# A change to a kernel

A Trainium2 kernel in Tile for eight cores. Each change is traced through the code before it is run; then its result is given, and at the end why.

## The inputs

From the reference program:

~~~python
D_MODEL = 1024
BATCH = 1
SEQ = 128
DEPTH = 2
DEC_BATCH = 1
DEC_SEQ = 256
PAST_LEN = 128
GRID_W = 64
HEAD_DIM = 64
N_Q_HEADS = 8
N_KV_HEADS = 2
Q_PER_KV = N_Q_HEADS // N_KV_HEADS
Q_W = N_Q_HEADS * HEAD_DIM
KV_W = N_KV_HEADS * HEAD_DIM
CONV_CH = D_MODEL // 2
CONV_K = 31
CONV_PAD = CONV_K // 2
MIX_WIDTH = Q_W + CONV_CH
IN_COLS = Q_W + 2 * KV_W + 2 * CONV_CH
AXIS_PAIRS = HEAD_DIM // 4
ROPE_THETA = 10000.0
Q_BLOCK = 128
N_EXPERTS = 16
N_GROUPS = 4
EXPERTS_PER_GROUP = N_EXPERTS // N_GROUPS
TOP_K = 2
D_FF_EXPERT = 512
EPS = 1e-6
kernel_name = 'hybrid_diffusion_attn_conformer_moe_step'
_drawn_inputs = setup_float32
def setup_float32(seed: int = 0) -> dict:
    key = jax.random.key(0)
    ks = jax.random.split(key, 24)
    f32 = jnp.float32
    nrm = lambda k, shape, s: jax.random.normal(k, shape, f32) * s
    return {
        'x_prompt': nrm(ks[0], (BATCH, SEQ, D_MODEL), 1.0),
        'x_sample': nrm(ks[1], (DEC_BATCH, DEC_SEQ, D_MODEL), 1.0),
        'cache_k': nrm(ks[2], (DEC_BATCH, DEPTH, PAST_LEN, N_KV_HEADS, HEAD_DIM), 1.0),
        'cache_v': nrm(ks[3], (DEC_BATCH, DEPTH, PAST_LEN, N_KV_HEADS, HEAD_DIM), 1.0),
        'c': nrm(ks[4], (DEC_BATCH, D_MODEL), 1.0),
        'c_ctx': nrm(ks[5], (D_MODEL,), 1.0),
        'w_mod': nrm(ks[6], (DEPTH, D_MODEL, 6 * D_MODEL), 0.5 * D_MODEL ** -0.5),
        'b_mod': nrm(ks[7], (DEPTH, 6 * D_MODEL), 0.02),
        'norm1_g': 1.0 + nrm(ks[8], (DEPTH, D_MODEL), 0.02),
        'norm2_g': 1.0 + nrm(ks[9], (DEPTH, D_MODEL), 0.02),
        'w_in': nrm(ks[10], (DEPTH, D_MODEL, IN_COLS), D_MODEL ** -0.5),
        'q_norm_g': 1.0 + nrm(ks[11], (DEPTH, HEAD_DIM), 0.02),
        'k_norm_g': 1.0 + nrm(ks[12], (DEPTH, HEAD_DIM), 0.02),
        'conv_dw_w': nrm(ks[13], (DEPTH, CONV_K, CONV_CH), CONV_K ** -0.5),
        'conv_dw_b': nrm(ks[14], (DEPTH, CONV_CH), 0.02),
        'conv_ln_g': 1.0 + nrm(ks[15], (DEPTH, CONV_CH), 0.02),
        'conv_ln_b': nrm(ks[16], (DEPTH, CONV_CH), 0.02),
        'w_out': nrm(ks[17], (DEPTH, MIX_WIDTH, D_MODEL), MIX_WIDTH ** -0.5),
        'w_router': nrm(ks[18], (D_MODEL, N_EXPERTS), D_MODEL ** -0.5),
        'b_router': nrm(ks[19], (N_EXPERTS,), 0.01),
        'w_gate': nrm(ks[20], (DEPTH, N_EXPERTS, D_MODEL, D_FF_EXPERT), D_MODEL ** -0.5),
        'w_up': nrm(ks[21], (DEPTH, N_EXPERTS, D_MODEL, D_FF_EXPERT), D_MODEL ** -0.5),
        'w_down': nrm(ks[22], (DEPTH, N_EXPERTS, D_FF_EXPERT, D_MODEL), D_FF_EXPERT ** -0.5),
    }
def setup_float32(seed=0):
    import zlib
    import numpy as np
    out = dict(_drawn_inputs(seed))
    spreads = {}
    factors = {'norm1_g': 2.955,
     'q_norm_g': 8.0,
     'k_norm_g': 3.035,
     'conv_dw_b': 3.196,
     'conv_ln_g': 6.242,
     'conv_ln_b': 5.532,
     'cache_k': 8.0,
     'cache_v': 8.0}
    for name, (base, spread) in spreads.items():
        noise = np.random.default_rng([zlib.crc32(name.encode()), seed]).standard_normal(out[name].shape)
        drawn = base * np.exp(spread * noise) if base else spread * noise
        out[name] = __import__('jax').numpy.asarray(drawn.astype(out[name].dtype))
    for name, factor in factors.items():
        out[name] = (out[name] * factor).astype(out[name].dtype)
    return out
def setup_inputs():
    return {k: jnp.asarray(v).astype(jnp.bfloat16) for k, v in setup_float32(0).items()}
~~~

## The kernel

This version passes the check below. Parts that the changes do not touch are left out, as marked.

~~~python
import numpy as np
import concourse.bass as bass
from concourse import mybir
ALL = ("core_a", "core_b", "hbm")
F32 = mybir.dt.float32
BF = mybir.dt.bfloat16
FP = mybir.dt.float16
ALU = mybir.AluOpType
ACT = mybir.ActivationFunctionType
AX = mybir.AxisListType
GROUPS = [list(range(8))]
EPS = 1e-6
SYNC = mybir.DependencyInfo(mybir.DependencyClass.Sync, mybir.DependencyReason.DATA)
def input_shard_spec():
    return {
# ... lines 16 to 19 left out
        "w_mod": (None, ALL, None),
        "cache_k": (None, None, None, "core_a", None),
        "cache_v": (None, None, None, "core_a", None),
        "conv_dw_w": (None, None, ALL),
        "conv_dw_b": (None, ALL),
        "w_gate": (None, ALL, None, None),
        "w_up": (None, ALL, None, None),
        "w_down": (None, ALL, None, None),
    }
def _rope_tables():
# ... lines 30 to 33 left out
    c = np.stack([cos, cos], axis=2).reshape(256, 64).T
    s = np.stack([-sin, sin], axis=2).reshape(256, 64).T
# ... lines 36 to 47 left out
class Stream:
    pass
def kernel(tc, ins, outs):
    nc = tc.nc
    V, S, P, T = nc.vector, nc.scalar, nc.gpsimd, nc.tensor
    rope_dram = nc.inline_tensor(_rope_tables(), name="rope_tab")
    identb_dram = nc.inline_tensor(np.eye(128).astype(mybir.dt.np(BF)), name="identb_tab")
    mats_dram = nc.inline_tensor(np.stack([_perm(), _blockones()], axis=1).astype(mybir.dt.np(BF)), name="mats_tab")
    ORDER = {mybir.EngineType.PE, mybir.EngineType.Activation, mybir.EngineType.DVE, mybir.EngineType.SP}
    with (
        tc.sbuf_pool(name="const", bufs=1) as cp,
        tc.sbuf_pool(name="wts", bufs=1) as wp,
        tc.sbuf_pool(name="w2", bufs=2) as wp2,
        tc.sbuf_pool(name="act", bufs=1) as ap,
        tc.sbuf_pool(name="act2", bufs=2) as ap2,
        tc.psum_pool(name="psS", bufs=5) as ppS,
        tc.psum_pool(name="psP", bufs=3) as ppP,
        tc.manual_schedule(engines=ORDER),
# ... lines 66 to 71 stand in the diff
            for prev, c in reversed(chain):
                left -= c
                if left < 0:
                    if throttle:
# ... lines 76 to 87 stand in the diff
        load_wmod(0, ((0, 1), (1, 2)))
        vm_in = cp.tile([128, 128], BF, name="vm_in")
        S.dma_start(out=vm_in[0:96, :], in_=ins["b_mod"][:, :].rearrange("l (q p) -> (l q) p", p=128))
        S.dma_start(out=vm_in[96:112, :], in_=ins["norm1_g"][:, :].rearrange("l (k p) -> (l k) p", p=128))
        S.dma_start(out=vm_in[112:128, :], in_=ins["norm2_g"][:, :].rearrange("l (k p) -> (l k) p", p=128))
        identb = cp.tile([128, 128], BF, name="identb")
        nc.sync.dma_start(out=identb[:], in_=identb_dram[:, :])
        xin = cp.tile([48, 1024], BF, name="xin")
        nc.sync.dma_start(out=xin[0:32, :], in_=ins["x_sample"][0])
        nc.sync.dma_start(out=xin[32:48, :], in_=ins["x_prompt"][0])
        pid = nc.sync.partition_id()
        own = pid // 4
        oth = 1 - own
        wqkv, wab, wout, wgu, wdn = [None, None], [None, None], [None, None], [None, None], [None, None]
        def load_win(l):
            w = wqkv[l] = wp2.tile([128, 8, 320], BF, name="wqkv", tag="wqkv")
            wi = ins["w_in"][l]
            for dst, src in ((0, pid * 64), (64, 512 + own * 64), (128, 640 + own * 64),
                             (192, 640 + oth * 64), (256, 512 + oth * 64)):
# ... lines 107 to 135 stand in the diff
        rope = cp.tile([128, 2, 256], F32, name="rope")
        cwin = cp.tile([16, 2, 128], BF, name="cwin")
        P.memset(cwin[:], 0.0)
        ck = cp.tile([128, 2, 64], BF, name="ck")
        cv = cp.tile([128, 2, 64], BF, name="cv")
        wr = cp.tile([128, 8, 16], BF, name="wr")
        br_bf = cp.tile([32, 16], BF, name="br_bf")
        load_win(0)
        wload(mats[:], mats_dram[:, :, :], 0.28)
        for h in range(2):
# ... lines 146 to 164 stand in the diff
        P.memset(lnones[:], 1.0 / 512.0)
        epsc = cp.tile([128, 1], F32, name="epsc")
        P.memset(epsc[:], EPS)
        onec = cp.tile([128, 1], F32, name="onec")
        P.memset(onec[:], 1.0)
        def tile(pool, s, shape, dt, name):
            n = name + s.name
            return pool.tile(shape, dt, name=n, tag=n)
        def gather(dst, src, stream):
            with tc.collective(replica_groups=GROUPS, shared_outs=[dst], sems=1, stream=stream) as cc:
                inc = cc.remote_dma_broadcast_einops(dst, src, remote_sem=cc.sems[0], repeat="R p f -> S p R f")
                cc.wait_inc(cc.sems[0], inc, acquire=[dst])
        def alltoall(dst, src, stream, pattern="R p S f -> S p R f"):
            with tc.collective(replica_groups=GROUPS, shared_outs=[dst], sems=1, stream=stream) as cc:
                inc = cc.remote_dma_broadcast_einops(dst, src, remote_sem=cc.sems[0], rearrange=pattern)
                cc.wait_inc(cc.sems[0], inc, acquire=[dst])
        def sigmoid(out, x, tmp):
            S.activation(tmp, x, ACT.Exp, scale=-1.0)
            S.activation(tmp, tmp, ACT.Ln, bias=onec[0:tmp.shape[0]])
            S.activation(out, tmp, ACT.Exp, scale=-1.0)
        ce = cp.tile([128, 2], F32, name="ce")
        S.activation(ce[:], cin[:], ACT.Exp, scale=-1.0)
        V.tensor_scalar(out=ce[:], in0=ce[:], scalar1=1.0, scalar2=None, op0=ALU.add)
        V.reciprocal(out=ce[:], in_=ce[:])
        cT = cp.tile([128, 2], FP, name="cT")
        V.tensor_tensor(out=cT[:], in0=ce[:], in1=cin[:], op=ALU.mult)
        vmps = ppP.tile([128, 128], BF, name="ps", tag="ps")
        T.transpose(vmps[:], vm_in[:], identb[:])
        vm = cp.tile([128, 128], F32, name="vm")
        V.tensor_copy(out=vm[:, 96:128], in_=vmps[:, 96:128])
        V.tensor_scalar(out=vm[:, 0:96], in0=vmps[:, 0:96], scalar1=0.125, scalar2=None, op0=ALU.mult)
# ... lines 196 to 201 stand in the diff
                         start=True, stop=True)
            nm = "%d_%d" % (l, i0)
            ml = cp.tile([128, 8 * n, 2], F32, name="ml" + nm, tag="ml%d" % n)
            b0 = 48 * l + 8 * i0
# ... lines 206 to 212 stand in the diff
                if i0 <= i < i1:
                    t = cp.tile([128, 8, 2], F32, name="%s_%d" % (a, l))
                    V.scalar_tensor_tensor(out=t[:], in0=m[:, i - i0], scalar=1.0,
                                           in1=vm[:, off + 8 * l:off + 8 * l + 8].unsqueeze(2).to_broadcast([128, 8, 2]),
                                           op0=ALU.add, op1=ALU.mult)
                    mods[l][a] = t[:]
            for i, a in ((0, "sh1"), (2, "g1"), (3, "sh2"), (5, "g2")):
                if i0 <= i < i1:
                    mods[l][a] = m[:, i - i0]
        def bck(m, v, nt):
            return m[:, :, v:v + 1].to_broadcast([128, 8, nt])
        sS, sP = Stream(), Stream()
        sS.name, sS.nt, sS.N, sS.v, sS.pp, sS.rows = "S", 32, 256, 0, ppS, slice(0, 32)
# ... lines 226 to 233 stand in the diff
            for k in range(8):
                T.transpose(xps[:, k, :], xin[s.rows, 128 * k:128 * k + 128], identb[s.rows, s.rows])
            V.tensor_copy(out=s.x[:], in_=xps[:])
            s.z = []
            for l in range(2):
                z = cp.tile([128, s.N + 32], FP, name="z%s%d" % (s.name, l))
                P.memset(z[:], 0.0)
                s.z.append(z)
        def norm_mod(s, a, sh, out):
# ... lines 243 to 249 stand in the diff
            xa = tile(ap, s, [128, 8, nt], F32, "xa")
            V.tensor_tensor(out=xa[:], in0=s.x[:], in1=bck(a(), s.v, nt), op=ALU.mult)
            r = tile(ap, s, [128, nt], F32, "rn")
            S.activation(r[:], sps[:], ACT.Ln, bias=epsc[:])
            S.activation(r[:], r[:], ACT.Exp, scale=-0.5)
            V.tensor_tensor(out=xa[:], in0=xa[:], in1=r[:].unsqueeze(1).to_broadcast([128, 8, nt]), op=ALU.mult)
            V.tensor_tensor(out=out, in0=xa[:], in1=bck(sh(), s.v, nt), op=ALU.add)
        def norm1(s, l):
            h = tile(ap, s, [128, 8, s.nt], FP, "h")
# ... lines 259 to 283 stand in the diff
        V.tensor_copy(out=ident_t[:], in_=identb[:])
        ident = ident_t[:]
        gsel = cp.tile([2, 2, 128], BF, name="gsel")
        for e in range(2):
            V.tensor_copy(out=gsel[:, e, :], in_=identb[0:2, e:e + 1].to_broadcast([2, 128]))
# ... lines 289 to 334 stand in the diff
                T.matmul(q[:], lhsT=wqkv[l][:, k, c0:c1], rhs=s.hall[:, :, k, :], start=k == 0, stop=k == 7)
            return q
        def head_sumsq(s, sq, rows):
            sp_ = ps(s, [128, s.N])
            T.matmul(sp_[0:rows], lhsT=blk[0:rows, 0:rows], rhs=sq[0:rows], start=True, stop=True)
            return sp_
        def head_rsqrt(s, sp_, rows):
            r = tile(ap, s, [128, s.N], F32, "hr")
            S.activation(r[0:rows], sp_[0:rows], ACT.Ln, bias=epsc[0:rows])
            S.activation(r[0:rows], r[0:rows], ACT.Exp, scale=-0.5)
            return r
        def attention(s, l):
# ... lines 347 to 352 stand in the diff
            if isS:
                V.tensor_copy(out=kT[:, 0:128], in_=kTc[:, l, :])
            qk = proj(s, l, 0, 128)
            sq = tile(ap, s, [128, N], BF, "hsq")
            S.square(sq[:], qk[:])
            X = tile(ap, s, [128, N], FP, "X")
# ... lines 359 to 365 stand in the diff
                T.matmul(rot[:], lhsT=permh[:], rhs=X[:], start=True, stop=True)
            r = head_rsqrt(s, sp_, 128)
            vT = tile(ap, s, [nv, N], FP, "vT")
            S.copy(out=vT[:], in_=vp[:])
            abp = ps(s, [128, 8, nt])
            for k in range(8):
                T.matmul(abp[:], lhsT=wab[l][:, k, :], rhs=s.hall[:, :, k, :], start=k == 0, stop=k == 7)
            if isS:
                t1 = tile(ap, s, [128, N], F32, "t1")
                V.tensor_tensor(out=t1[:], in0=X[:], in1=Ct[:, l], op=ALU.mult)
                t2 = tile(ap, s, [128, N], F32, "t2")
                V.tensor_tensor(out=t2[:], in0=rot[:], in1=St[:, l], op=ALU.mult)
                V.tensor_tensor(out=t1[:], in0=t1[:], in1=t2[:], op=ALU.add)
                V.tensor_tensor(out=qT[:], in0=t1[0:64], in1=r[0:64], op=ALU.mult)
                V.tensor_tensor(out=kT[:, 128:384], in0=t1[hi], in1=r[hi], op=ALU.mult)
            else:
# ... lines 382 to 388 stand in the diff
                    T.transpose(vtp[:, t, :], vT[:, 128 * t:128 * t + 128], identh[0:64, 0:64])
                elif t == 0:
                    T.transpose(vtp[:].rearrange("p t d -> p (t d)"), vT[:], identh[:])
            sc = []
            for i in range(nq):
                sc.append(ps(s, [128, 128 * nk]))
                T.matmul(sc[i][:], lhsT=qT[:, 128 * i:128 * i + 128], rhs=kT[:], start=True, stop=True)
            mx = [tile(ap, s, [128, 1], F32, "mx%d" % i) for i in range(nq)]
            for i in range(nq):
                V.tensor_reduce(out=mx[i][:], in_=sc[i][:], axis=AX.X, op=ALU.max, negate=True)
            v = s.v_sb = tile(ap, s, [128, 2, 64], FP, "v")
            eb = tile(ap, s, [64, N], F32, "eb")
            sigmoid(eb[:], abp[hi].rearrange("p r t -> p (r t)"), eb[:])
            pe = [tile(ap, s, [128, 128 * nk], FP, "pe%d" % i) for i in range(nq)]
            sm = [tile(ap, s, [128, 1], F32, "sm%d" % i) for i in range(nq)]
            for i in range(nq):
                S.activation(pe[i][:], sc[i][:], ACT.Exp, bias=mx[i][:], accum_out=sm[i][:])
            S.copy(out=v[:], in_=vtp[:])
            for rr in range(2):
                V.tensor_tensor(out=s.z[l][64 * rr:64 * rr + 64, 15 - rr:15 - rr + N], in0=eb[:],
                                in1=abp[0:64].rearrange("p r t -> p (r t)"), op=ALU.mult)
# ... lines 410 to 416 stand in the diff
                T.matmul(cps[hi], lhsT=cdiag[:, l, j, :], rhs=s.z[l][:, 2 * j:2 * j + N], start=j == 0, stop=j == 15)
            S.activation(mix[hi].rearrange("p r t -> p (r t)"), cps[hi], ACT.Identity, bias=vt[hi, 46 + l:47 + l])
            pT = tile(ap, s, [128, nk, N], FP, "pT")
            for i in range(nq):
                pps = ps(s, [128, nk, 128], FP)
# ... lines 422 to 428 stand in the diff
                T.matmul(o[:], lhsT=vv, rhs=pT[:, t, :], start=t == 0, stop=t == nk - 1)
# ... lines 430 to 436 stand in the diff
            for j in range(8):
                T.matmul(lps[hi, 0, :], lhsT=lnones[hi], rhs=mixr[hi, j, :], start=j == 0, stop=j == 7)
            mean = tile(ap, s, [128, nt], F32, "mean")
            V.tensor_copy(out=mean[hi], in_=lps[hi, 0, :])
# ... lines 441 to 447 stand in the diff
            S.square(m2[hi], lps[hi, 0, :])
            V.tensor_tensor(out=m2[hi], in0=lps[hi, 1, :], in1=m2[hi], op=ALU.subtract)
            V.tensor_scalar(out=m2[hi], in0=m2[hi], scalar1=0.0, scalar2=None, op0=ALU.max)
            rl = tile(ap, s, [128, nt], F32, "rl")
            S.activation(rl[hi], m2[hi], ACT.Ln, bias=epsc[hi])
            S.activation(rl[hi], rl[hi], ACT.Exp, scale=-0.5)
            V.tensor_tensor(out=zn[hi], in0=zn[hi], in1=vt[hi, 48 + 8 * l:56 + 8 * l].unsqueeze(2).to_broadcast(shp), op=ALU.mult)
            mo = tile(ap, s, [128, 8, nt], FP, "mo")
            V.tensor_copy(out=mo[0:64], in_=mixr[0:64])
            V.tensor_tensor(out=zn[hi], in0=zn[hi], in1=rl[hi].unsqueeze(1).to_broadcast(shp), op=ALU.mult)
            V.tensor_tensor(out=zn[hi], in0=zn[hi], in1=vt[hi, 64 + 8 * l:72 + 8 * l].unsqueeze(2).to_broadcast(shp), op=ALU.add)
# ... lines 459 to 479 stand in the diff
            ko = proj(s, l, 256, 320)
            sq = tile(ap, s, [64, N], BF, "hsqo")
# ... lines 482 to 494 stand in the diff
            kv = tile(ap, s, [128, 2, 2, 64], BF, "kv")
            V.tensor_copy(out=kv[:, 0], in_=kps[:])
# ... lines 497 to 503 stand in the diff
            for k in range(8):
                T.matmul(rps[:], lhsT=h2[:, k, :], rhs=wr[:, k, :], start=k == 0, stop=k == 7)
            def t(shape, name):
                return tile(ap, s, shape, F32, name)
            sg = t([nt, 16], "sg")
            S.activation(sg[:], rps[:], ACT.Exp, scale=-1.0)
            V.tensor_scalar(out=sg[:], in0=sg[:], scalar1=1.0, scalar2=None, op0=ALU.add)
            V.reciprocal(out=sg[:], in_=sg[:])
            sb = t([nt, 16], "sb")
            V.tensor_tensor(out=sb[:], in0=sg[:], in1=br[0:nt], op=ALU.add)
            s4 = sb[:].rearrange("p (g e) -> p g e", e=4)
            pr = t([nt, 4, 6], "pr")
            V.tensor_tensor(out=pr[:, :, 0:3], in0=s4[:, :, 0:3], in1=s4[:, :, 1:4], op=ALU.add)
            V.tensor_tensor(out=pr[:, :, 3:5], in0=s4[:, :, 0:2], in1=s4[:, :, 2:4], op=ALU.add)
            V.tensor_tensor(out=pr[:, :, 5:6], in0=s4[:, :, 0:1], in1=s4[:, :, 3:4], op=ALU.add)
            gs = t([nt, 4], "gs")
            V.tensor_reduce(out=gs[:], in_=pr[:], axis=AX.X, op=ALU.max)
            gm = t([nt, 1], "gm")
            V.tensor_reduce(out=gm[:], in_=gs[:], axis=AX.X, op=ALU.max)
            off = t([nt, 4], "off")
            V.tensor_scalar(out=off[:], in0=gs[:], scalar1=gm[:], scalar2=-1.0e30, op0=ALU.is_lt, op1=ALU.mult)
            mk = t([nt, 16], "mk")
            V.tensor_tensor(out=mk[:].rearrange("p (g e) -> p g e", e=4), in0=s4,
                            in1=off[:].unsqueeze(2).to_broadcast([nt, 4, 4]), op=ALU.add)
            t8 = t([nt, 8], "t8")
            V.max(out=t8[:], in_=mk[:])
            gw = t([nt, 16], "gw")
            gsum = t([nt, 1], "gsum")
            V.scalar_tensor_tensor(out=gw[:], in0=mk[:], scalar=t8[:, 1:2], in1=sg[:], op0=ALU.is_ge, op1=ALU.mult,
                                   accum_out=gsum[:])
# ... lines 534 to 553 stand in the diff
            pend = None
            def post(c, gu):
                eg = tile(ap2, s, [128, N], F32, "eg")
                sigmoid(eg[:], gu[:, 0, :], eg[:])
                V.tensor_tensor(out=eg[:], in0=eg[:], in1=gu[:, 0, :], op=ALU.mult)
                V.tensor_tensor(out=hid[:, c, :], in0=eg[:], in1=gu[:, 1, :], op=ALU.mult)
            def gate(e):
                V.tensor_tensor(out=hid[:, 4 * e:4 * e + 4, :], in0=hid[:, 4 * e:4 * e + 4, :],
# ... lines 562 to 567 stand in the diff
                for j in range(2):
                    for k in range(8):
# ... lines 570 to 582 stand in the diff
                dp = ps(s, [128, 8, nt])
                for ef in range(8):
                    T.matmul(dp[:], lhsT=wdn[l][ef // 4][:, ef % 4, 128 * d:128 * d + 128], rhs=hid[:, ef, :],
                             start=ef == 0, stop=ef == 7)
                i, kk = d // 4, d % 4
# ... lines 588 to 606 stand in the diff
                for k in range(4):
                    T.transpose(yp[:, k, :], s.x[:, 4 * i + k, :], ident)
# ... lines 609 to 633 stand in the diff
~~~

## The check

Each version is built for the chip and then run in the instruction-level simulator with its race detector on. The run must end, and the outputs must be finite and agree with the reference within bounds. A version can fail by a data race, a semaphore race, a deadlock, NaN or inf, wrong values, a read of memory that it has not written, or a refusal by the build. The simulator fills memory that was never written with NaN and refuses most reads of bytes that still belong to an earlier tile. Tile gives a tile its slot at its first write; tiles of one tag take their slots in the order in which the code first writes them, while other ready work may be reordered; a deadlock over slots is found when the kernel is built. The race detector takes semaphore waits and drains, with what follows from them, as order. Queue order serves between TensorE's matmuls and transposes, except in the row-tile case below; on another engine it does not order a compute instruction's write after an earlier compute instruction's read, whatever the distance. It also counts as data races, when nothing orders them, two engines on one PSUM bank and 32-partition quadrant, reads included; two matmuls from different row tiles of one tiling mode into one bank and quadrant; and two Pool instructions in which different Q7 cores both read or both write the same 16 partitions, the cores being counted from each operand's start partition. A wait on an engine's compute instruction covers its earlier compute instructions. Most reads of SBUF or PSUM bytes last written under another tensor's name are refused, padding included.

## Change 1, to the kernel above

~~~diff
--- before.py
+++ after.py
@@ -66,6 +66,7 @@
     ):
         S.preload_act_table_set("natural_log_exp_and_others")
         chain = []
+        clock = [0.0, 1.5]
         def wload(out, in_, cost=1.57, throttle=True):
             d = nc.sync.dma_start(out=out, in_=in_)
             left = 3.2 - cost
@@ -76,12 +77,15 @@
                         tc.add_manual_dep(d.ins, prev.ins.name, SYNC, reason="bounded queue")
                     break
             chain.append((d, cost))
+            clock[1] = max(clock[1], clock[0]) + cost
+            return clock[1] + 2.2
         wmod = [None, None]
+        arrive = {}
         def load_wmod(l, pieces):
             if wmod[l] is None:
                 wmod[l] = wp.tile([128, 6144], BF, name="wmod%d" % l, tag="wmod")
             for i0, i1 in pieces:
-                wload(wmod[l][:, 1024 * i0:1024 * i1], ins["w_mod"][l, :, 1024 * i0:1024 * i1], 0.78 * (i1 - i0))
+                arrive["wmod", l] = wload(wmod[l][:, 1024 * i0:1024 * i1], ins["w_mod"][l, :, 1024 * i0:1024 * i1], 0.78 * (i1 - i0))
         cin = cp.tile([128, 2], BF, name="cin")
         S.dma_start(out=cin[:, 0:1], in_=ins["c"][:, :].rearrange("o p -> p o"))
         S.dma_start(out=cin[:, 1:2], in_=ins["c_ctx"][:].rearrange("(p o) -> p o", o=1))
@@ -107,29 +111,35 @@
                 wload(w[:, :, dst:dst + 64], wi[:, bass.ds(src, 64)].rearrange("(k p) c -> p k c", p=128), 0.73)
             w = wab[l] = wp2.tile([128, 8, 128], BF, name="wab", tag="wab")
             for half in range(2):
-                wload(w[:, :, 64 * half:64 * half + 64],
+                arrive["win", l] = wload(w[:, :, 64 * half:64 * half + 64],
                       wi[:, bass.ds(768 + 512 * half + pid * 64, 64)].rearrange("(k p) c -> p k c", p=128), 0.73)
         def load_wout(l):
             w = wout[l] = wp.tile([128, 8, 1024], BF, name="wout", tag="wout")
             for q in range(2):
                 for h in range(2):
-                    wload(w[64 * h:64 * h + 64, 4 * q:4 * q + 4, :],
+                    arrive["wout", l] = wload(w[64 * h:64 * h + 64, 4 * q:4 * q + 4, :],
                           ins["w_out"][l, 512 * h + 256 * q:512 * h + 256 * q + 256].rearrange("(s p) d -> p s d", p=64))
+        def load_gu(l, e):
+            if e == 0:
+                wgu[l], wdn[l] = [], []
+            w = wp.tile([128, 8, 2, 512], BF, name="wgu%d" % e, tag="wgu%d" % e)
+            for q in range(2):
+                for j, n in enumerate(("w_gate", "w_up")):
+                    arrive["gu", l, e] = wload(w[:, 4 * q:4 * q + 4, j, :],
+                                               ins[n][l, e, 512 * q:512 * q + 512].rearrange("(k p) f -> p k f", p=128))
+            wgu[l].append(w)
+        def load_dn(l, e):
+            w = wp.tile([128, 4, 1024], BF, name="wdn%d" % e, tag="wdn%d" % e)
+            for q in range(2):
+                arrive["dn", l, e] = wload(w[:, 2 * q:2 * q + 2, :],
+                                           ins["w_down"][l, e, 256 * q:256 * q + 256].rearrange("(f p) d -> p f d", p=128))
+            wdn[l].append(w)
         def load_experts(l):
-            wgu[l], wdn[l] = [], []
-            for e in range(2):
-                w = wp.tile([128, 8, 2, 512], BF, name="wgu%d" % e, tag="wgu%d" % e)
-                for q in range(2):
-                    for j, n in enumerate(("w_gate", "w_up")):
-                        wload(w[:, 4 * q:4 * q + 4, j, :],
-                              ins[n][l, e, 512 * q:512 * q + 512].rearrange("(k p) f -> p k f", p=128))
-                wgu[l].append(w)
-            for e in range(2):
-                w = wp.tile([128, 4, 1024], BF, name="wdn%d" % e, tag="wdn%d" % e)
-                for q in range(2):
-                    wload(w[:, 2 * q:2 * q + 2, :],
-                          ins["w_down"][l, e, 256 * q:256 * q + 256].rearrange("(f p) d -> p f d", p=128))
-                wdn[l].append(w)
+            for f in (load_gu, load_dn):
+                for e in range(2):
+                    f(l, e)
+        def arrived(*key):
+            return lambda: key in arrive and arrive[key] <= clock[0]
         mats = cp.tile([128, 2, 128], BF, name="mats")
         vt_in = cp.tile([80, 128], BF, name="vt_in")
         P.memset(vt_in[:], 0.0)
@@ -146,19 +156,15 @@
             wload(vt_in[44:46, 64 * h:64 * h + 64], (ins["q_norm_g"], ins["k_norm_g"])[h][:, :], 0.1)
         wload(vt_in[46:48, 64:128], ins["conv_dw_b"][:, :], 0.1)
         wload(vt_in[48:64, 64:128], ins["conv_ln_g"][:, :].rearrange("l (s p) -> (l s) p", p=64), 0.1)
-        wload(vt_in[64:80, 64:128], ins["conv_ln_b"][:, :].rearrange("l (s p) -> (l s) p", p=64), 0.1)
+        arrive["small",] = wload(vt_in[64:80, 64:128], ins["conv_ln_b"][:, :].rearrange("l (s p) -> (l s) p", p=64), 0.1)
         wload(rope[:], rope_dram[:, :, :], 0.76)
         for l in range(2):
             flat = ins["conv_dw_w"][l].flatten()
             wload(cwin[0:15, l, :], flat[0:1920].rearrange("(j c) -> j c", c=128), 0.1)
             wload(cwin[15:16, l, 0:64], flat[1920:1984].rearrange("(j c) -> j c", c=64), 0.1)
         wload(ck[:], ins["cache_k"][0, :, :, 0, :].rearrange("l t d -> t l d"), 0.2)
-        wload(cv[:], ins["cache_v"][0, :, :, 0, :].rearrange("l t d -> t l d"), 0.2)
-        load_wmod(0, ((2, 4), (4, 6)))
-        wload(wr[:], ins["w_router"][:, :].rearrange("(k p) e -> p k e", p=128), 0.45)
-        wload(br_bf[:], ins["b_router"][:].rearrange("(o e) -> o e", o=1).to_broadcast([32, 16]), 0.1)
-        load_wout(0)
-        load_experts(0)
+        arrive["small2",] = wload(cv[:], ins["cache_v"][0, :, :, 0, :].rearrange("l t d -> t l d"), 0.2)
+        ready = {}
         ones_bf = cp.tile([128, 128], BF, name="ones_bf")
         P.memset(ones_bf[:], 1.0 / 1024.0)
         lnones = cp.tile([128, 64], BF, name="lnones")
@@ -196,6 +202,7 @@
         mods = [dict(), dict()]
         def modulation(l, i0, i1):
             n = i1 - i0
+            yield 0, arrived("wmod", l)
             mps = ppS.tile([128, 8 * n, 2], F32, name="ps", tag="ps")
             for q in range(8 * n):
                 T.matmul(mps[:, q, :], lhsT=wmod[l][:, 1024 * i0 + 128 * q:1024 * i0 + 128 * q + 128], rhs=cT[:],
@@ -206,7 +213,8 @@
             V.tensor_tensor(out=ml[:], in0=mps[:], in1=vm[:, b0:b0 + 8 * n].unsqueeze(2).to_broadcast([128, 8 * n, 2]), op=ALU.add)
             mall = ap.tile([128, 8, 16 * n], F32, name="mall" + nm, tag="mall")
             gather(mall[:], ml[:].rearrange("p q v -> p (q v)"), "M")
-            yield 5.0
+            mods[l]["sent%d" % i0] = True
+            yield 0.2 * n, 3.5 + 0.2 * n
             m = cp.tile([128, n, 8, 2], F32, name="m" + nm)
             V.tensor_reduce(out=m[:].rearrange("p i k v -> p (i k v)"), in_=mall[:].rearrange("p r f -> p f r"), axis=AX.X, op=ALU.add)
             for i, a, off in ((1, "a1", 96), (4, "a2", 112)):
@@ -226,8 +234,6 @@
         sP.name, sP.nt, sP.N, sP.v, sP.pp, sP.rows = "P", 16, 128, 1, ppP, slice(32, 48)
         def ps(s, shape, dt=F32):
             return s.pp.tile(shape, dt, name="ps", tag="ps")
-        mod_a = modulation(0, 0, 2)
-        next(mod_a)
         for s in (sS, sP):
             s.x = cp.tile([128, 8, s.nt], F32, name="x" + s.name)
             xps = ps(s, [128, 8, s.nt], BF)
@@ -243,7 +249,7 @@
             nt = s.nt
             sq = tile(ap, s, [128, 8, nt], BF, "sq")
             S.square(sq[:], s.x[:])
-            yield 0.7
+            yield 0, 0.6
             sps = ps(s, [128, nt])
             for k in range(8):
                 T.matmul(sps[:], lhsT=ones_bf[:], rhs=sq[:, k, :], start=k == 0, stop=k == 7)
@@ -259,25 +265,28 @@
             yield from norm_mod(s, lambda: mods[l]["a1"], lambda: mods[l]["sh1"], h[:])
             s.hall = tile(ap, s, [128, 8, 8, s.nt], FP, "hall")
             gather(s.hall[:].rearrange("p r k t -> p r (k t)"), h[:].rearrange("p k t -> p (k t)"), s.name)
-            yield 4.5
-        def interleave(chain_, bulk):
-            live = True
-            for w in chain_:
-                while live and w > 0:
-                    t = next(bulk, None)
-                    live = t is not None
-                    w -= t if live else 0
-            if live:
-                for _ in bulk:
-                    pass
-        def run(*gens):
-            for g in gens:
-                for _ in g:
-                    pass
-        def lockstep(*gens):
-            gens = list(gens)
-            while gens:
-                gens = [g for g in gens if next(g, None) is not None]
+            clock[1] = max(clock[1], clock[0]) + s.nt / 22
+            yield 0.2, 4.2 + s.nt / 22
+        procs = []
+        def spawn(prio, gen):
+            procs.append([0.0, prio, len(procs), gen])
+        def drive():
+            while procs:
+                best = None
+                for p in procs:
+                    ok = p[0]() if callable(p[0]) else p[0] <= clock[0]
+                    if ok and (best is None or p[1] < best[1]):
+                        best = p
+                if best is None:
+                    later = [p[0] for p in procs if not callable(p[0])] + [a for a in arrive.values() if a > clock[0]]
+                    clock[0] = min(t for t in later if t > clock[0])
+                    continue
+                step = next(best[3], None)
+                if step is None:
+                    procs.remove(best)
+                else:
+                    clock[0] += step[0]
+                    best[0] = step[1] if callable(step[1]) else clock[0] + step[1]
         identh = cp.tile([128, 128], FP, name="identh")
         V.tensor_copy(out=identh[:], in_=identb[:])
         ident_t = cp.tile([128, 128], F32, name="ident")
@@ -289,46 +298,52 @@
         idd = cp.tile([128, 64], F32, name="idd")
         V.tensor_copy(out=idd[0:64, :], in_=identb[0:64, 0:64])
         V.tensor_copy(out=idd[64:128, :], in_=identb[64:128, 64:128])
-        run(mod_a)
-        lockstep(norm1(sS, 0), norm1(sP, 0))
         permh = cp.tile([128, 128], FP, name="permh")
-        V.tensor_copy(out=permh[:], in_=mats[:, 0, :])
         blk = mats[:, 1, :]
-        vps = ppP.tile([128, 80], BF, name="ps", tag="ps")
-        T.transpose(vps[:], vt_in[:], identb[0:80, 0:80])
         vt = cp.tile([128, 80], F32, name="vt")
-        V.tensor_copy(out=vt[:], in_=vps[:])
         gq = cp.tile([128, 2], F32, name="gq")
-        V.tensor_scalar(out=gq[0:64], in0=vt[0:64, 44:46], scalar1=0.125, scalar2=None, op0=ALU.mult)
-        V.tensor_copy(out=gq[64:128], in_=vt[64:128, 44:46])
         gqh = cp.tile([128, 2], FP, name="gqh")
-        V.tensor_copy(out=gqh[:], in_=gq[:])
-        gsp = ppP.tile([128, 2], F32, name="ps", tag="ps")
-        T.matmul(gsp[:], lhsT=permh[:], rhs=gqh[:], start=True, stop=True)
         gsw = cp.tile([128, 2], F32, name="gsw")
-        V.tensor_copy(out=gsw[:], in_=gsp[:])
         Ct = cp.tile([128, 2, 256], F32, name="Ct")
         St = cp.tile([128, 2, 256], F32, name="St")
-        cwps = ppP.tile([128, 2, 16], BF, name="ps", tag="ps")
-        for l in range(2):
-            T.transpose(cwps[:, l, :], cwin[:, l, :], identb[0:16, 0:16])
         cwT = cp.tile([128, 2, 16], F32, name="cwT")
-        V.tensor_copy(out=cwT[:], in_=cwps[:])
         cdiag = cp.tile([128, 2, 16, 64], BF, name="cdiag")
         kTc = cp.tile([64, 2, 128], FP, name="kTc")
-        ckp = ppP.tile([64, 2, 128], BF, name="ps", tag="ps")
-        for l in range(2):
-            T.transpose(ckp[:, l, :], ck[:, l, :], identb[:])
-        S.copy(out=kTc[:], in_=ckp[:])
         cvh = cp.tile([128, 2, 64], FP, name="cvh")
-        S.copy(out=cvh[:], in_=cv[:])
         br = cp.tile([32, 16], F32, name="br")
         def tables(l):
             V.tensor_scalar(out=Ct[:, l], in0=rope[:, 0], scalar1=gq[:, l:l + 1], scalar2=None, op0=ALU.mult)
             V.tensor_scalar(out=St[:, l], in0=rope[:, 1], scalar1=gsw[:, l:l + 1], scalar2=None, op0=ALU.mult)
             V.tensor_tensor(out=cdiag[:, l], in0=idd[:].unsqueeze(1).to_broadcast([128, 16, 64]),
                             in1=cwT[:, l, :].unsqueeze(2).to_broadcast([128, 16, 64]), op=ALU.mult)
-        tables(0)
+        def constants():
+            yield 0, arrived("small")
+            V.tensor_copy(out=permh[:], in_=mats[:, 0, :])
+            vps = ppP.tile([128, 80], BF, name="ps", tag="ps")
+            T.transpose(vps[:], vt_in[:], identb[0:80, 0:80])
+            V.tensor_copy(out=vt[:], in_=vps[:])
+            V.tensor_scalar(out=gq[0:64], in0=vt[0:64, 44:46], scalar1=0.125, scalar2=None, op0=ALU.mult)
+            V.tensor_copy(out=gq[64:128], in_=vt[64:128, 44:46])
+            V.tensor_copy(out=gqh[:], in_=gq[:])
+            yield 0.1, 1.0
+            gsp = ppP.tile([128, 2], F32, name="ps", tag="ps")
+            T.matmul(gsp[:], lhsT=permh[:], rhs=gqh[:], start=True, stop=True)
+            V.tensor_copy(out=gsw[:], in_=gsp[:])
+            yield 0, arrived("small2")
+            cwps = ppP.tile([128, 2, 16], BF, name="ps", tag="ps")
+            for l in range(2):
+                T.transpose(cwps[:, l, :], cwin[:, l, :], identb[0:16, 0:16])
+            V.tensor_copy(out=cwT[:], in_=cwps[:])
+            ckp = ppP.tile([64, 2, 128], BF, name="ps", tag="ps")
+            for l in range(2):
+                T.transpose(ckp[:, l, :], ck[:, l, :], identb[:])
+            S.copy(out=kTc[:], in_=ckp[:])
+            S.copy(out=cvh[:], in_=cv[:])
+            tables(0)
+            ready["const"] = True
+            yield 0, lambda: ready.get("moe")
+            V.tensor_copy(out=br[:], in_=br_bf[:])
+            tables(1)
         def proj(s, l, c0, c1):
             q = ps(s, [c1 - c0, s.N])
             for k in range(8):
@@ -347,6 +362,8 @@
             N, nt = s.N, s.nt
             hi = slice(64, 128)
             isS = s is sS
+            u = N / 300
+            yield 0, lambda: arrived("win", l)() and ready.get("const")
             nk, nq = (3, 2) if isS else (1, 1)
             kT = tile(ap, s, [64, 128 * nk], FP, "kT")
             qT = tile(ap, s, [64, N], FP, "qT")
@@ -359,7 +376,7 @@
             V.tensor_copy(out=X[:], in_=qk[:])
             nv = 64 if isS else 128
             vp = proj(s, l, 128, 128 + nv)
-            yield 0.8
+            yield 2 * u, 0.7
             sp_ = head_sumsq(s, sq, 128)
             if isS:
                 rot = ps(s, [128, N])
@@ -382,7 +399,7 @@
                 for dst, rows in ((kT, hi), (qT, slice(0, 64))):
                     V.scalar_tensor_tensor(out=dst[:], in0=X[rows], scalar=gq[rows, l:l + 1], in1=r[rows],
                                            op0=ALU.mult, op1=ALU.mult)
-            yield 1.2
+            yield u + 0.2, 1.0
             vtp = ps(s, [128, 2, 64], FP)
             for t in range(2):
                 if isS:
@@ -410,7 +427,7 @@
             for i in range(nq):
                 V.reciprocal(out=sm[i][:], in_=sm[i][:])
                 V.tensor_scalar(out=pe[i][:], in0=pe[i][:], scalar1=sm[i][:], scalar2=None, op0=ALU.mult)
-            yield 2.2
+            yield 0.5 * u, 2.2
             mix = tile(ap, s, [128, 8, nt], FP, "mix")
             cps = ps(s, [128, N])
             for j in range(16):
@@ -422,7 +439,7 @@
                 for t in range(nk):
                     T.transpose(pps[:, t, :], pe[i][:, 128 * t:128 * t + 128], identh[:])
                 V.tensor_copy(out=pT[:, :, 128 * i:128 * i + 128], in_=pps[:])
-            yield 0.8
+            yield 2.4 * u, 0.6
             o = ps(s, [64, N])
             vs = [cvh[:, l, :], v[:, 0, :], v[:, 1, :]] if isS else [v[:, 0, :]]
             for t, vv in enumerate(vs):
@@ -430,7 +447,7 @@
             V.tensor_copy(out=mix[0:64].rearrange("p r t -> p (r t)"), in_=o[:])
             mixr = tile(ap, s, [128, 8, nt], FP, "mixr")
             alltoall(mixr[:], mix[:], s.name)
-            yield 2.6
+            yield 0.3, 3.0
             zsq = tile(ap, s, [128, 8, nt], BF, "zsq")
             S.square(zsq[hi], mixr[hi])
             lps = ps(s, [128, 2, nt])
@@ -441,7 +458,7 @@
             zn = tile(ap, s, [128, 8, nt], F32, "zn")
             shp = [64, 8, nt]
             V.tensor_tensor(out=zn[hi], in0=mixr[hi], in1=mean[hi].unsqueeze(1).to_broadcast(shp), op=ALU.subtract)
-            yield 0.3
+            yield 0.22, 0
             for j in range(8):
                 T.matmul(lps[hi, 1, :], lhsT=lnones[hi], rhs=zsq[hi, j, :], start=j == 0, stop=j == 7)
             m2 = tile(ap, s, [128, nt], F32, "m2")
@@ -459,21 +476,26 @@
             tz = tile(ap, s, [128, 8, nt], F32, "tz")
             sigmoid(tz[hi], zn[hi], tz[hi])
             V.tensor_tensor(out=mo[hi], in0=tz[hi], in1=zn[hi], op=ALU.mult)
-            yield 4.0
+            yield 0.22, 4.0
+            yield 0, arrived("wout", l)
             wps = ps(s, [128, 8, nt])
             for k in range(8):
                 for j in range(8):
                     T.matmul(wps[:, k, :], lhsT=wout[l][:, j, 128 * k:128 * k + 128], rhs=mo[:, j, :], start=j == 0, stop=j == 7)
+            s.used_wout[l] = True
             tr = tile(ap, s, [128, 8, nt], F32, "tr")
             V.tensor_tensor(out=tr[:], in0=wps[:], in1=bck(mods[l]["g1"], s.v, nt), op=ALU.mult)
             V.tensor_tensor(out=s.x[:], in0=s.x[:], in1=tr[:], op=ALU.add)
+            yield 1.8, 0.9
+            yield 0, lambda: "a2" in mods[l]
             h2 = s.h2 = tile(ap, s, [128, 8, nt], FP, "h2")
             yield from norm_mod(s, lambda: mods[l]["a2"], lambda: mods[l]["sh2"], h2[:])
             s.hall2 = tile(ap, s, [128, 8, 8, nt], FP, "hall2")
             gather(s.hall2[:].rearrange("p r k t -> p r (k t)"), h2[:].rearrange("p k t -> p (k t)"), s.name)
             s.kT = kT
             s.gbc = None
-            yield 1.5
+            clock[1] = max(clock[1], clock[0]) + nt / 22
+            yield 0.2, 0
         def cache_out(l):
             s, hi = sP, slice(64, 128)
             N = s.N
@@ -482,13 +504,13 @@
             S.square(sq[:], ko[:])
             Xo = tile(ap, s, [64, N], FP, "Xo")
             V.tensor_copy(out=Xo[:], in_=ko[:])
-            yield 0.8
+            yield 0.45, 0.7
             r = head_rsqrt(s, head_sumsq(s, sq, 64), 64)
             kTo = tile(ap, s, [64, N], FP, "kTo")
             gk = tile(ap, s, [64, 1], F32, "gk")
             V.tensor_copy(out=gk[:], in_=gq[hi, l:l + 1])
             V.scalar_tensor_tensor(out=kTo[:], in0=Xo[:], scalar=gk[:], in1=r[0:64], op0=ALU.mult, op1=ALU.mult)
-            yield 1.6
+            yield 0.1, 1.6
             kps = ps(s, [128, 2, 64], FP)
             T.transpose(kps[:, 0, :], s.kT[:], identh[0:64, 0:64])
             T.transpose(kps[:, 1, :], kTo[:], identh[0:64, 0:64])
@@ -497,7 +519,7 @@
             V.tensor_copy(out=kv[:, 1], in_=s.v_sb[:])
             nc.scalar.dma_start(out=outs[2][0, l], in_=kv[:, 0])
             nc.scalar.dma_start(out=outs[3][0, l], in_=kv[:, 1])
-            yield 0.1
+            yield 0.1, 0
         def router(s):
             nt, h2 = s.nt, s.h2
             rps = ps(s, [nt, 16])
@@ -534,20 +556,20 @@
             V.reciprocal(out=gsum[:], in_=gsum[:])
             gates = t([nt, 16], "gates")
             V.tensor_scalar(out=gates[:], in0=gw[:], scalar1=gsum[:], scalar2=None, op0=ALU.mult)
-            yield 4.0
+            yield 0.2, 4.5
             gps = ps(s, [16, nt])
             T.transpose(gps[:], gates[:], ident_t[0:nt, 0:nt])
             gT = tile(ap, s, [16, nt], FP, "gT")
             V.tensor_copy(out=gT[:], in_=gps[:])
             ge = tile(ap, s, [2, 8, nt], FP, "ge")
             alltoall(ge[:], gT[:], s.name, "R (S e) f -> S e R f")
-            yield 2.6
+            yield 0.05, 3.0
             s.gbc = tile(ap, s, [128, 2, s.N], FP, "gbc")
             gp = ps(s, [128, 2, s.N])
             for e in range(2):
                 T.matmul(gp[:, e, :], lhsT=gsel[:, e, :], rhs=ge[:].rearrange("p r t -> p (r t)"), start=True, stop=True)
             S.copy(out=s.gbc[:], in_=gp[:])
-            yield 0.1
+            yield 0.2, 0
         def experts(s, l):
             N, nt = s.N, s.nt
             hid = tile(ap, s, [128, 8, N], BF, "hid")
@@ -562,6 +584,8 @@
                                 in1=s.gbc[:, e, :].unsqueeze(1).to_broadcast([128, 4, N]), op=ALU.mult)
             for c in range(8):
                 e, f = c // 4, c % 4
+                if f == 0:
+                    yield 0, arrived("gu", l, e)
                 if pend is not None:
                     post(*pend)
                 gu = ps(s, [128, 2, N])
@@ -570,13 +594,15 @@
                         T.matmul(gu[:, j, :], lhsT=wgu[l][e][:, k, j, 128 * f:128 * f + 128],
                                  rhs=s.hall2[:, :, k, :], start=k == 0, stop=k == 7)
                 pend = (c, gu)
-                if c == 7:
-                    assert s.gbc is not None
-                    gate(0)
-                yield 16 * N / 2400
+                if f == 3:
+                    s.used_gu[l][e] = True
+                yield 16 * N / 2400, 0
+            yield 0, lambda: s.gbc is not None
+            gate(0)
             post(*pend)
             gate(1)
-            yield 0.8
+            yield 0, 1.0
+            yield 0, arrived("dn", l, 1)
             send = [tile(ap2, s, [128, 8, 4, nt], BF, "send") for i in range(2)]
             recv = s.recv = [tile(ap2, s, [128, 8, 4 * nt], BF, "recv") for i in range(2)]
             for d in range(8):
@@ -588,19 +614,19 @@
                 S.mul(out=send[i][:, :, kk, :], in_=dp[:], mul=mods[l]["g2"][:, d, s.v:s.v + 1])
                 if kk == 3:
                     alltoall(recv[i][:], send[i][:].rearrange("p s k t -> p s (k t)"), s.name)
-                yield 8 * N / 2400
+                yield 8 * N / 2400, 0
+            s.used_dn[l] = True
         def residual(s):
             nt = s.nt
-            yield 2.5
+            yield 0, 3.2
             for i in range(2):
                 fp = ps(s, [128, 4, nt])
                 for r in range(8):
                     T.matmul(fp[:].rearrange("p k t -> p (k t)"), lhsT=identb[:], rhs=s.recv[i][:, r, :], start=r == 0, stop=r == 7)
                 V.tensor_tensor(out=s.x[:, 4 * i:4 * i + 4, :], in0=s.x[:, 4 * i:4 * i + 4, :], in1=fp[:], op=ALU.add)
+            yield 0.4, 0.4
         def result(s, out):
             nt = s.nt
-            yield from residual(s)
-            yield 0.6
             yt = tile(ap, s, [nt, 1024], BF, "yt")
             for i in range(2):
                 yp = ps(s, [nt, 4, 128])
@@ -609,25 +635,54 @@
                 S.copy(out=yt[:, 512 * i:512 * i + 512], in_=yp[:].rearrange("p k d -> p (k d)"))
             yall = wp.tile([nt, 8, 1024], BF, name="yall" + s.name, tag="wout" if s is sS else "wgu0")
             gather(yall[:], yt[:], s.name)
-            yield 2.0
+            yield 0.5, 2.0
             nc.sync.dma_start(out=out.rearrange("(r t) d -> t r d", t=nt), in_=yall[:])
-        def seq(*gens):
-            for g in gens:
-                yield from g
-        def late_tables():
-            tables(1)
-            yield 0.1
-        mod_b = modulation(0, 2, 6)
-        next(mod_b)
-        interleave(attention(sS, 0), mod_b)
-        V.tensor_copy(out=br[:], in_=br_bf[:])
-        load_wmod(1, ((0, 2), (2, 4), (4, 6)))
-        load_win(1)
-        interleave(seq(router(sS), attention(sP, 0), router(sP), cache_out(0), late_tables(), modulation(1, 0, 6)), experts(sS, 0))
-        load_wout(1)
-        interleave(seq(residual(sS), norm1(sS, 1), attention(sS, 1)), experts(sP, 0))
-        load_experts(1)
-        run(residual(sP), norm1(sP, 1))
-        interleave(seq(router(sS), attention(sP, 1), router(sP)), experts(sS, 1))
-        interleave(seq(cache_out(1), result(sS, outs[1][0])), experts(sP, 1))
-        run(result(sP, outs[0][0]))
+        def stream(s, out):
+            p = 0 if s is sS else 1
+            for l in range(2):
+                yield 0, lambda: "a1" in mods[l]
+                yield from norm1(s, l)
+                yield from attention(s, l)
+                spawn(2 + p, router(s))
+                if s is sP:
+                    spawn(5, cache_out(l))
+                done = []
+                spawn(8 + p, moe(s, l, done))
+                yield 0, lambda: done
+                yield from residual(s)
+            yield from result(s, out)
+        def moe(s, l, done):
+            yield 0, 2.5 + s.nt / 22
+            ready["moe"] = True
+            yield from experts(s, l)
+            done.append(True)
+        def loads():
+            load_wmod(0, ((2, 4), (4, 6)))
+            wload(wr[:], ins["w_router"][:, :].rearrange("(k p) e -> p k e", p=128), 0.45)
+            wload(br_bf[:], ins["b_router"][:].rearrange("(o e) -> o e", o=1).to_broadcast([32, 16]), 0.1)
+            load_wout(0)
+            load_experts(0)
+            yield 0, lambda: "sent2" in mods[0]
+            load_wmod(1, ((0, 2), (2, 4), (4, 6)))
+            load_win(1)
+            spawn(4, modulation(1, 0, 6))
+            yield 0, lambda: sS.used_wout[0] and sP.used_wout[0]
+            load_wout(1)
+            for e in range(2):
+                yield 0, lambda: sS.used_gu[0][e] and sP.used_gu[0][e]
+                load_gu(1, e)
+            yield 0, lambda: sS.used_dn[0] and sP.used_dn[0]
+            for e in range(2):
+                load_dn(1, e)
+        for s in (sS, sP):
+            s.used_wout, s.used_dn, s.used_gu = [False, False], [False, False], [[False, False], [False, False]]
+        spawn(0, modulation(0, 0, 2))
+        spawn(0, stream(sS, outs[1][0]))
+        spawn(1, stream(sP, outs[0][0]))
+        spawn(-1, constants())
+        spawn(-2, loads())
+        def later():
+            yield 0, lambda: "a1" in mods[0]
+            yield from modulation(0, 2, 6)
+        spawn(2, later())
+        drive()
~~~

### Trace

1. The hunks in diff order.
- `wload` now advances a modelled clock and returns an arrival estimate; `arrive` collects these under tuple keys.
- `load_experts` is split into `load_gu` and `load_dn`, with tags wgu0, wgu1, wdn0, wdn1 unchanged.
- The late layer-0 loads move into a generator `loads()`.
- `modulation` waits on `arrived("wmod", l)` and sets `mods[l]["sent%d"]`.
- `interleave`, `run` and `lockstep` give way to `procs`, `spawn` and `drive`, which order the emitted code by priority and modelled time.
- The straight-line constant setup (`permh`, `vt`, `gq`, `gsw`, `cwT`, `kTc`, `cvh`, `br`) becomes `constants()`.
- `attention`, `cache_out`, `router`, `experts` and `residual` yield pairs and may wait on lambdas.
- The tail becomes `stream`, `moe`, `loads` and `later`, spawned with priorities.

2. Does `drive` itself run? Each `spawn` appends `[0.0, prio, n, gen]`; the ready process of lowest priority number is stepped. At clock 0 `loads` (-2) runs first, and issues wmod pieces 2 to 6, wr, br_bf, wout and the experts. It then waits on `"sent2" in mods[0]`. `constants` (-1) waits on `arrived("small")`, `modulation(0, 0, 2)` on wmod, and both streams on `"a1" in mods[l]`. With nothing ready, the clock jumps to the next value in `arrive` that is above it. Future arrivals exist, so `min` has an argument. Keys match: `arrive["small",]` stores `("small",)`, which is what `arrived("small")` forms.

3. Is `arrive["wmod", 0]` overwritten by the later pieces before `modulation(0, 0, 2)` looks? Yes, in the first step of `loads`. The effect is a later start only, since the estimate never replaces a tile dependency. That closes as a matter of timing.

4. Is the wmod slot of layer 0 handed over safely? `load_wmod(1, ...)` is emitted after `sent2`, which stands after the 32 matmul groups of `modulation(0, 2, 6)`. All readers of the old tile are then already in the code. For `mall`, `modulation(1, 0, 6)` waits at least 6*0.78 + 2.2 = 6.9 on the model. The reduce of the previous `mall` is due 0.8 + 4.3 = 5.1 after its send, and has priority 2 against 4. The old `mall` is read first.

5. Is `mods[l]["g1"]` present when `attention` reads it? The read precedes the new wait `"a2" in mods[l]`. For l = 0, `later` becomes ready as soon as a1 exists. It runs in the stream's first gap, and needs about 5 units plus interruptions. The stream still has its gather (4.2 and more), the mixing alltoall (3.0) and a 4.0 wait before the `g1` line. For l = 1 one modulation sets a1 and g1 with no yield between. The key is there in both layers.

6. PSUM slots across yields. In pool P (3 banks) `attention` holds `vp` over `yield 2 * u, 0.7`, then `abp` over `yield u + 0.2, 1.0`. After it `abp`, `vtp` and `sc[0]` make 3, all consumed before the next yield. In pool S (5 banks) the same point holds `abp`, `vtp` and two `sc`, which is 4. `modulation` takes one bank of S and consumes it without a yield between. `experts` holds one `gu` over a yield; `router` and `cache_out` hold none over theirs. A stream does not enter its next `attention` until `done`. No count exceeds the pool.

7. Who writes the tiles that moved into `constants()`, before their first reads? `permh`, `gq`, `gqh`, `gsw`, `Ct`, `St`, `cdiag`, `kTc` and `cvh` precede `ready["const"] = True`, and `attention` opens with `yield 0, lambda: arrived("win", l)() and ready.get("const")`. `blk` is a view of the loaded `mats`. Those are closed by that yield.

8. `vt` and `cwT` are written before `ready["const"] = True` too; the one left open is `br`. The new code reads:
`yield 0, lambda: ready.get("moe")`
`V.tensor_copy(out=br[:], in_=br_bf[:])`
Its reader is in `router`: `V.tensor_tensor(out=sb[:], in0=sg[:], in1=br[0:nt], op=ALU.add)`. Is `ready["moe"]` set before the first router is stepped? It is set in `moe`:
`yield 0, 2.5 + s.nt / 22`
`ready["moe"] = True`
Run by hand for stream S, l = 0. `attention` ends, then `spawn(2 + p, router(s))` adds a process at time 0.0, priority 2. In the same step `spawn(8 + p, moe(s, l, done))` adds one at priority 8. The stream then waits on `done`. Both new processes are ready, and 2 beats 8, so `router(sS)` is stepped before `moe` is even entered. Had `moe` been entered, its flag would still come 2.5 + 32/22 = 3.95 later.

9. Does `router` yield before it touches `br`? From `rps = ps(s, [nt, 16])` through the matmuls, `sg`, `sb`, `mk`, `gw` and `gates` there is no yield; the first is `yield 0.2, 4.5` after `gates`. So the read of `br` lies in its first step.

10. Could stream P set the flag first? Its own router is spawned at priority 3 and its `moe` at 9, in the same step. Whichever stream finishes `attention(…, 0)` first, its router comes before any `moe` has set the flag. No other line sets `ready["moe"]`. The removed tail had `V.tensor_copy(out=br[:], in_=br_bf[:])` ahead of every `router`; that order is gone.

11. Can the engine order repair it? DVE is in `ORDER`, so its instructions keep the code's order: the add on `br` is emitted before the copy into `br`. A dependency tracked from code order makes the copy a write after that read, not a producer. `br = cp.tile([32, 16], F32, name="br")` has a single allocation and no memset, so at the read no instruction has written those bytes.

12. The rest, briefly. `yallS` shares tag "wout" and could be emitted near the P stream's last wout matmuls; this lies far later than step 8. `load_gu(1, e)` and `load_dn(1, e)` follow the `used_*` flags of both streams. `cache_out` reads `s.kT` and `s.v_sb` before the lower-priority `moe` of its stream finishes. None is met before `br`.

13. Weighing: the read of `br` before its only write is certain on every modelled schedule, and the first router meets it. The most natural report is a read of unwritten memory. If the bytes were fetched as NaN instead, gates would go bad; a build stop over the slotless tile is a smaller possibility. The forecast is a read of never-written memory at `in1=br[0:nt]`.

Verdict before the run: it reads memory that it has not written, or goes out of bounds (chance of passing: 4 in 100).

### Result

The version read memory that it had not written, or went out of bounds.

~~~text
concourse.bass_interp.WorkerFailure: Worker process crashed during simulation: 1 (exit code 1), 2 (exit code 1), 3 (exit code 1), 4 (exit code 1), 5 (exit code 1), 6 (exit code 1), 7 (exit code 1), 8 (exit code 1)
Worker 1 raised RuntimeError: Attempt to read data for sbuf tensor br_237 (id: 49) accessed memory that's uninitialized
(The other workers' errors are in this exception's `raised`, and on stderr.)
~~~

## Trying a fix

Steps 8 to 11 found this fault. The message's `br_237` is the tile `br`: its only write, in `constants()`, waits for `ready["moe"]`, which comes after the first router's read. A repair must write `br` before either router; the wait on `"a2" in mods[l]` can guard that.

~~~diff
--- before.py
+++ after.py
@@ -343,5 +343,4 @@
             ready["const"] = True
             yield 0, lambda: ready.get("moe")
-            V.tensor_copy(out=br[:], in_=br_bf[:])
             tables(1)
         def proj(s, l, c0, c1):
@@ -685,4 +684,5 @@
             yield 0, lambda: "a1" in mods[0]
             yield from modulation(0, 2, 6)
+            V.tensor_copy(out=br[:], in_=br_bf[:])
         spawn(2, later())
         drive()
~~~

The last step of `modulation(0, 2, 6)` sets a2 and runs on into the copy without a yield. Both streams wait for a2 before spawning a router, so the write precedes every read. The load of `br_bf` was emitted in the first step of `loads`. No yield, tile or bank is added, so the rest of the emitted order stays. The remaining risk is a fault in the new interleaving that the crash hid, such as the reuse of tag "wout". Chance of passing: 84 in 100.

The patched version passed the check.

The pass confirms that writing `br` in the step that sets a2 closes the read, and that no other fault shows under the check; the patched version was not run on a chip. The patch cures the fault and keeps the change. The copy no longer waits for `ready["moe"]`, and its place in the step that sets a2 rests on `modulation` having no yield after a2. By the code's order, a copy just before `ready["const"] = True` would also serve; that was not run.

## Why change 1 failed

Tile takes its dependencies from the order in which the code emits instructions, so a write emitted after a read cannot supply it. Before the change the straight-line tail put the copy ahead of every `router(...)`; that order alone protected the read, since `br` has no memset.

A chip would be harmed too: by the code's order the first router adds whatever bytes SBUF holds to the scores that select experts.

The trace in hindsight. Step 8 decided it: priority 2 before 8, and the flag 2.5 + 32/22 = 3.95 later. Step 9 closed the way out, since `router` had no yield before the read. Step 10's claim that no other line sets `ready["moe"]` holds in the printed code.

Step 7 is false in one point. It counts `Ct`, `St` and `cdiag` among the tiles written before `ready["const"] = True` and closed by the opening yield of `attention`; that holds for layer 0 only. `tables(1)` writes their layer-1 halves after `yield 0, lambda: ready.get("moe")`. They are in time for another reason: `stream` waits for `done` before layer 1, `moe` appends to `done` only in a step after the one that sets the flag, and `constants` at priority -1 goes ahead of `moe` and of both streams.

Step 6 is incomplete: it does not list `lps`, which `attention` holds over `yield 0.22, 0`. That is one bank at a point where the stream holds no other, so its conclusion stands.

Step 12's `yallS` and the load order rested on little tracing; the patched version's pass speaks for them under the check only.

To carry over. When straight-line setup becomes generators ordered by priority and flags, check for each moved write that it is emitted before the step that holds the first read can run. A reader's process may start earlier if it waits before that read.
